# A change to a kernel

A Trainium2 kernel in raw Bass. Each change is traced through the code before it is run; then its result is given, and at the end why.

## The inputs

From the reference program:

~~~python
D_MODEL = 1024
BATCH = 1
SEQ = 1024
DEPTH = 1
DEC_BATCH = 8
DEC_SEQ = 1
PAST_LEN = 1024
PAGE_SIZE = 128
HEAD_DIM = 64
H_FOX = 6
H_SB = 6
FOX_W = H_FOX * HEAD_DIM
SB_W = H_SB * HEAD_DIM
D_LRU = D_MODEL - FOX_W - SB_W
LRU_BLOCKS = 4
LRU_BW = D_LRU // LRU_BLOCKS
LRU_C = 8.0
LRU_CONV = 4
D_FF = 2816
FFN_CONV = 3
Q_BLOCK = 128
DN_ALPHA = (2 * DEPTH) ** 0.25
DN_BETA = (8 * DEPTH) ** -0.25
LN_EPS = 1e-5
FGATE_BIAS = 3.0
IN_SIZES = (FOX_W, FOX_W, FOX_W, H_FOX, SB_W, SB_W, SB_W, D_LRU, D_LRU)
IN_SCALES = (1.0, 1.0, DN_BETA, 1.0, 1.0, 1.0, DN_BETA, 1.0, 1.0)
IN_SPLITS = tuple(int(v) for v in np.cumsum(IN_SIZES)[:-1])
kernel_name = "hybrid_fox_sb_rglru_step"
~~~

The reference program's inputs, by name, type and shape:

~~~text
x_prompt: float32 [1, 1024, 1024]
x_sample: float32 [8, 1, 1024]
cache_fox_k: float32 [1, 80, 128, 6, 64]
cache_fox_v: float32 [1, 80, 128, 6, 64]
cache_fox_logf: float32 [1, 80, 128, 6]
cache_sb_k: float32 [1, 80, 128, 6, 64]
cache_sb_v: float32 [1, 80, 128, 6, 64]
state_lru_h: float32 [1, 8, 256]
state_lru_conv: float32 [1, 8, 3, 256]
state_ffn_conv: float32 [1, 8, 2, 2816]
page_table: int32 [8, 8]
c_prompt: float32 [1, 1024]
c_sample: float32 [8, 1024]
w_ada: float32 [1, 1024, 6144]
b_ada: float32 [1, 6144]
w_in: float32 [1, 1024, 2822]
b_fgate: float32 [1, 6]
w_lru_conv: float32 [1, 4, 256]
b_lru_conv: float32 [1, 256]
w_rgate: float32 [1, 4, 64, 64]
b_rgate: float32 [1, 256]
w_igate: float32 [1, 4, 64, 64]
b_igate: float32 [1, 256]
lru_lambda: float32 [1, 256]
w_out: float32 [1, 1024, 1024]
ln1_g: float32 [1, 1024]
ln1_b: float32 [1, 1024]
w_up: float32 [1, 1024, 5632]
w_ffn_conv: float32 [1, 3, 2816]
b_ffn_conv: float32 [1, 2816]
w_down: float32 [1, 2816, 1024]
ln2_g: float32 [1, 1024]
ln2_b: float32 [1, 1024]
~~~

## The kernel

This version passes the check below. Parts that the changes do not touch are left out, as marked.

~~~python
import concourse.bass as bass
from concourse import mybir
from concourse.alu_op_type import AluOpType as ALU
from contextlib import ExitStack
F32 = mybir.dt.float32
F32R = mybir.dt.float32r
I32 = mybir.dt.int32
ACT = mybir.ActivationFunctionType
AX = mybir.AxisListType
ds = bass.ds
P = 128
def hybrid_step(nc, i, o):
    SEQ, D = i["x_prompt"].shape[1:]
    NB = i["x_sample"].shape[0]
    TOK = SEQ + NB
    NCH = 3
    CH = TOK // NCH
    KT = D // P
    TT = SEQ // P
    HD = i["cache_fox_k"].shape[4]
    H = i["cache_fox_k"].shape[3]
    W = H * HD
    WT = W // P
# ... lines 24 to 37 left out
    with ExitStack() as ctx:
# ... lines 39 to 44 left out
        f_scr = nc.dram_tensor("f_scr", [2, H, SEQ], F32).ap()
        sq_scr = nc.dram_tensor("sq_scr", [NB, 2 * W], F32).ap()
        mix_scr = nc.dram_tensor("mix_scr", [2 * (W // P), P, SEQ], F32).ap()
        ps = ctx.enter_context(nc.psum_tensor("ps", [P, 8, 512], F32))
        psA, psB, psT = ps[:, 0:3], ps[:, 3:6], ps[:, 6:8]
        proj_ps = (psA, psB)
        ps_val, ps_dense = psB[:, 1], psB[:, 2]
        ident = sb("ident", [P, P])
# ... lines 53 to 61 left out
        w_hi = sb("w_hi", [P, 2, KT, P], F32R)
# ... lines 63 to 82 left out
        R48 = NB * H
# ... lines 84 to 119 left out
        tok = sbA("tok", [P, 2, TT, P])
# ... lines 121 to 135 left out
        z_fox = scores[:, 0].rearrange("p k b h -> p k (b h)")
# ... lines 137 to 154 left out
        pt = raw_flat.rearrange("p (u e n) -> p u e n", u=2, e=2)
# ... lines 156 to 227 left out
        s_pm = sem("s_pm")
# ... lines 229 to 236 left out
        t_m = sem("t_m")
        t_e = sem("t_e")
# ... lines 239 to 257 left out
        g_wh = sem("g_wh")
# ... lines 259 to 262 left out
        o_ev = sem("o_ev")
# ... lines 264 to 309 left out
        NP2 = 2 * WT
        IN_TILES = [("q", 0), ("q", 1), ("q", 2), ("f", 0), ("k", 0), ("v", 0),
# ... lines 312 to 319 left out
        NIN = len(IN_TILES)
        assert sum(PHASES) == NIN and WT == 3 and TT == 8
        PRE = NCH * PHASES[0]
# ... lines 323 to 334 left out
        UNITS = [(t, qb, c) for t in range(NP2) for qb in range(TT) for c in range(qb // 4 + 1)]
        NU = len(UNITS)
# ... lines 337 to 355 left out
        def pr_before(u):
            mine = set(halves(u))
            old = [v for v in range(u) if mine & set(halves(v))]
            return old[-1] if old else None
        SLOT_DENSE = {}
        SPLIT_AT = {}
        at = PRE
# ... lines 363 to 380 left out
        TURN = {}
# ... lines 382 to 395 left out
        SB_Z = SB_K + 14
        V_AT = SB_Z + 4
        G0, G1 = LATE + 5, LATE + 14
        AFTER = {16: "bias", 18: "kf", 19: "peak", 21: "level", 24: "own", 26: "vf", SB_Z + 2: "tail",
# ... lines 400 to 412 left out
        JOB = {u: u for u in range(PRE)}
        at = PRE
# ... lines 415 to 438 left out
        DENSE_END = JOB[NCH * NIN - 1] + 1
        def y_bank(n):
            return (psT[:, 0:2], psB[:, 1:3])[n % 2]
        SPANS = [(0, 3 * P), (5 * P, TOK), (3 * P, 5 * P)]
        TILES = [(0, 1, 2), (5, 6, 7, TT), (3, 4)]
        ORDER = [tt for tiles in TILES for tt in tiles]
        AT = {tt: n for n, tt in enumerate(ORDER)}
# ... lines 446 to 453 stand in the diff
        def tok_cols(tt):
            return slice(tt * P, tt * P + P) if tt < TT else slice(SEQ, TOK)
# ... lines 456 to 466 stand in the diff
        def out_bank(c, m):
            return EARLY[c, m] if (c, m) in EARLY else mm_bank(m)
        def h2_bank(n):
            return psA[:, 1 + n % 2] if n < 2 * KT else psT[:, n % 2]
# ... lines 471 to 494 left out
        def _(sp):
# ... lines 496 to 500 left out
            def ada_load(n, slot, free):
                sp.wait_ge(s_amm, free)
                sp.dma_start(w_ada1[:, slot], w_ada[:, :, ds(ADA_COL[n] * 512, 512)]).then_inc(s_al[slot], 16)
# ... lines 504 to 532 left out
            def f_load(t):
                for par in range(2):
                    r0 = 64 * par + 32 * (t % 2)
                    src = f_scr[:, 2 * t + par]
                    sp.dma_start(f_rq[r0:r0 + 2].bitcast(F32), src).then_inc(s_fl, 16)
                    sp.dma_start(f_rk[r0 + 2:r0 + 4].bitcast(F32), src).then_inc(s_fl, 16)
            def pages_of(first, step):
                return [sp.value_load(table[0:1, ds(first + x * step, 1)], min_val=0, max_val=NPOOL - 1) for x in range(4)]
            def page_load(pool, half, x, page):
                sp.dma_start(k_page[:, half, x, 0:W], pool[ds(page, 1)].rearrange("a t w -> (a t) w")).then_inc(s_kl[half], 16)
            def k_pages(b, kind):
                r = NB * kind + b
                for half in range(2):
                    pages = pages_of(b * NPG + NPG // 2 * half, 1)
                    sp.wait_ge(s_kf[half], r + 1)
# ... lines 548 to 556 left out
            def v_pages(n, pages):
                following = None
                for kind in range(2):
                    if n:
                        sp.wait_ge(s_pm, JOB[("fv%d", "sv%d")[kind] % (n - 1)] + 1)
# ... lines 562 to 578 left out
            sp.dma_start(o["p_fox_logf"][0, 0].rearrange("(t p) h -> p t h", p=P), lg_out[:, 0:TT]).then_inc(s_lo_, 16)
            sp.dma_start(o["s_fox_logf"][0, :, 0], lg_out[0:NB, TT]).then_inc(s_lo_, 16)
# ... lines 581 to 624 left out
            for c in range(3):
                nf = min(8, FT - 8 * c)
                sp.wait_ge(y_f, 2 * c + 2)
                src, cols = ffn_rows[c][:, 0:nf], slice(8 * c * P, (8 * c + nf) * P)
# ... lines 629 to 685 left out
        def _(dve):
# ... lines 687 to 689 left out
            nc.vector.scalar_tensor_tensor(out=c_rows, in0=c_rows, scalar=1.0, in1=c_half,
                                           op0=ALU.add, op1=ALU.mult).then_inc(s_csil, 1)
# ... lines 692 to 699 left out
            nc.vector.tensor_copy(cT[:, :, 0:NC], psT[:, 0, 0:KT * NC].rearrange("p (k c) -> p k c", c=NC)).then_inc(s_vte, 1)
            dve.wait_ge(s_vt, 2)
            nc.vector.tensor_copy(vecT[:, 0:NVA + NVB + NVC], psT[:, 1, 0:NVA + NVB + NVC]).then_inc(s_vte, 1)
            nc.vector.tensor_copy(vecT[:, A_SFC:A_SFC + NVD], psT[:, 0, 0:NVD]).then_inc(s_vte, 1)
            dve.wait_ge(s_vte, 3)
            def mod_evict(n, chunk, bank):
                dve.wait_ge(s_atr, n + 1)
                rows = bank.rearrange("p (k c) -> p k c", c=NC)
                nc.vector.tensor_tensor(modT[:, ds(4 * chunk, 4)], rows, vecT[:, ds(4 * chunk, 4)].rearrange("p (k c) -> p k c", c=1).to_broadcast([P, 4, NC]),
                                        ALU.add).then_inc(s_aev, 1)
            V = nc.vector
            def split(n):
                slot, cols = n % 2, H if IN_TILES[n][0] == "f" else P
                dve.wait_ge(s_wl[slot], 16 * (n // 2 + 1))
                if n >= 2:
                    dve.wait_ge(s_pm, JOB[NCH * (n - 1) - 1] + 1)
                V.tensor_copy(w_hi[:, slot, :, 0:cols], w_raw[:, slot, :, 0:cols]).then_inc(s_whi, 1)
# ... lines 717 to 719 left out
            def mod_pair(fh):
# ... lines 721 to 726 left out
                nc.vector.tensor_scalar(modT[:, k], modT[:, k], 1.0, None, ALU.add).then_inc(s_one, 1)
# ... lines 728 to 738 left out
            nc.vector.tensor_tensor(hs_full[:], psB[:, 2, 0:KT * NB].rearrange("p (k b) -> p k b", b=NB), modT[:, KT:2 * KT, 1:NC], ALU.mult).then_inc(s_hs, 1)
            dve.wait_ge(s_hs, 1)
            nc.vector.tensor_tensor(hs_full[:], hs_full[:], modT[:, 0:KT, 1:NC], ALU.add).then_inc(s_hs, 1)
            dve.wait_ge(s_hs, 2)
            nc.vector.tensor_copy(acts_hi[:, :, SEQ:TOK], hs_full[:]).then_inc(s_hs, 1)
            dve.wait_ge(s_hs, 3)
            nc.vector.tensor_tensor(acts_lo[:, :, SEQ:TOK], hs_full[:], acts_hi[:, :, SEQ:TOK].bitcast(F32), ALU.subtract).then_inc(s_hs, 1)
            V.memset(smp_rows[0:NB, W:W + 1], 1.0)
            for half in range(2):
                V.memset(k_page[:, half, :, W:W + 1], 1.0).then_inc(s_kf[half], 1)
            dve.sem_inc(s_km, 4)
            def reduce(r):
                kind, b, half = r // (2 * NB), r // 2 % NB, r % 2
                pages = k_page[:, half, :, 0:W]
                dve.wait_ge(s_ql, 16 * (r // 2 + 1))
                dve.wait_ge(s_kl[half], 64 * (r // 2 + 1))
                V.tensor_tensor(pages, pages, q_row[:].rearrange("p (a w) -> p a w", a=1).to_broadcast([P, NPG // 2, W]), ALU.mult).then_inc(s_km, 1)
                dve.wait_ge(s_km, r + 5)
                V.tensor_reduce(scores[:, kind, NPG // 2 * half:NPG // 2 * half + NPG // 2, b],
                                pages.rearrange("p a (h d) -> p a h d", d=HD), AX.X, ALU.add).then_inc(s_kf[half], 1)
# ... lines 759 to 801 left out
            V.tensor_scalar(modT[:, 4 * KT:5 * KT], modT[:, 4 * KT:5 * KT], 1.0, None, ALU.add).then_inc(s_one, 1)
            dve.wait_ge(s_fp, 1)
            V.tensor_copy(lg_out[:, 0:TT], ps_val[:, 0:TT * H].rearrange("p (t h) -> p t h", h=H))
            V.tensor_copy(lg_out[0:NB, TT], ps_val[0:NB, TT * H:TT * H + H]).then_inc(s_fp, 1)
            def take_scores(u):
                t, qb, c = UNITS[u]
# ... lines 808 to 814 stand in the diff
                    last = V.tensor_scalar(pr[:, halves(u)[hd], 0:n], score_bank(u)[:, hd, 0:n], -1.0, f_min[:, r, hd, 0:1] if c else None,
                                           ALU.mult, ALU.min, accum_out=f_min[:, r, hd, c:c + 1])
                last.then_inc(f_m, 1)
            def normalise(u):
# ... lines 819 to 822 left out
                for hd in range(2):
                    last = V.tensor_scalar(probs_of(u, hd), probs_of(u, hd), f_inv[:, x % 4, hd:hd + 1], None, ALU.mult)
                last.then_inc(f_n, 1)
            def break_stick(u):
# ... lines 827 to 833 left out
                for hd in range(2):
                    dve.wait_ge(b_s, 2 * x + hd + 1)
# ... lines 836 to 850 left out
            def emptied(name, ins):
                ins.then_inc(s_pe, 1)
                dve.wait_ge(s_pe, JOB[name] + 1)
            def over_pages(ap, n=R48):
                return ap.rearrange("p (a n) -> p a n", a=1).to_broadcast([ap.shape[0], NPG, n])
            def set_up():
# ... lines 857 to 866 left out
                dstep(V.tensor_tensor(d_spread[:], lg_smp[:].rearrange("p (b a) -> p b a", a=1).to_broadcast([H, NB, H]),
                                      ident[0:H, 0:H].rearrange("p (a h) -> p a h", a=1).to_broadcast([H, NB, H]), ALU.mult))
# ... lines 869 to 871 left out
            def later_pages(out, src):
                dstep(V.memset(out[:, NPG - 1], 0.0))
                for p in reversed(range(NPG - 1)):
                    dstep(V.tensor_tensor(out[:, p], out[:, p + 1], src[:, p + 1], ALU.add))
# ... lines 876 to 882 stand in the diff
                    DV["sums"] = dd
                if g == 17:
                    for half in range(2):
                        dve.wait_ge(s_kf[half], NB + 1)
                    dve.wait_ge(s_pm, JOB["bias"] + 1)
                    emptied("bias", V.scalar_tensor_tensor(out=z_fox, in0=z_fox, scalar=SCALE,
                                                           in1=ps_dense[:, 0:NPG * R48].rearrange("p (k n) -> p k n", k=NPG), op0=ALU.mult, op1=ALU.add))
                    dstep(V.tensor_reduce(sums[:, 0], z_fox.rearrange("p k n -> p n k"), AX.X, ALU.max))
# ... lines 891 to 897 left out
                    DV["peak"] = dd
                if g == 20:
                    dve.wait_ge(s_pm, JOB["peak"] + 1)
                    V.tensor_copy(d_small[:, 1:2], ps_dense[0:R48, P:P + 1])
# ... lines 902 to 910 stand in the diff
                    DV["own"] = dd
                if g == 25:
                    dve.wait_ge(s_pm, JOB["own"] + 1)
                    emptied("own", V.tensor_copy(d_self[:], ps_dense[0:NB, 0:R48]))
                if g == SB_Z:
                    for half in range(2):
                        dve.wait_ge(s_kf[half], 2 * NB + 1)
# ... lines 918 to 924 left out
                    later_pages(sums, sp_pages)
                    DV["tail"] = dd
                if g == SB_Z + 3:
                    dve.wait_ge(s_pm, JOB["tail"] + 1)
# ... lines 929 to 934 stand in the diff
            def take_set(name):
                kind, n = "fs".index(name[0]), int(name[2:])
                dve.wait_ge(s_pm, JOB[name] + 1)
                if name[1] == "o":
                    heads = ps_dense[:, 0:WT * P].rearrange("p (v b c) -> p v b c", v=WT, c=32)[:, :, :, 0:H]
                    emptied(name, V.tensor_reduce(d_out[:, kind * WT:kind * WT + WT, n * 4:n * 4 + 4], heads, AX.X, ALU.add))
                    return
                cols = W + 1 - kind
                acc, new = d_acc[:, kind, 0:cols], ps_dense[:, 0:cols]
# ... lines 944 to 974 left out
            def lru_step(g):
# ... lines 976 to 979 left out
                for t, at in enumerate((G0, G1)):
# ... lines 981 to 985 left out
                    if g == at + 2:
                        dve.wait_ge(s_pe, JOB["r%d2" % t] + 1)
                        rstep(V.tensor_scalar(r, r, r_c[:, 2, t:t + 1], 0.0, ALU.mult, ALU.min))
                        RV["log", t] = rd
                    if g == at + 3:
                        dve.wait_ge(s_pe, JOB["i%d2" % t] + 1)
# ... lines 992 to 1014 left out
            def mix_low(n):
                t, qb, c = UNITS[HALVES[n]]
                half = slice(qb // 4 * 512, qb // 4 * 512 + 512)
# ... lines 1018 to 1021 left out
                V.tensor_tensor(acts_lo[:, t, half] if last else mix_lo[:], mix_lo[:].bitcast(F32), hi, ALU.subtract).then_inc(v_l, 1)
            def split_into(m, slot, round_, hi, lo, nk=KT):
                dve.wait_ge(g_wl[slot], 16 * round_)
                V.tensor_copy(hi, w_raw[:, slot, 0:nk]).then_inc(g_wh, 1)
                dve.wait_ge(g_wh, m + 1)
                V.tensor_tensor(lo, w_raw[:, slot, 0:nk], hi.bitcast(F32), ALU.subtract).then_inc(g_ws, 1)
            def g_split(m, slot, round_, nk=KT):
                dve.wait_ge(g_pm, m + 1)
                split_into(m, slot, round_, w_hi[:, slot, 0:nk], w_lo[:, slot, 0:nk], nk)
            dve.sem_inc(g_ws, 2)
            for g in range(NU + V_LAG):
# ... lines 1033 to 1036 left out
                    normalise(g - 1)
                if g == HALF_U:
                    dve.wait_ge(f_s, HALF_U)
                    V.memset(stick[:, :, SEQ:SEQ + 1], 1.0).then_inc(s_fz, 1)
                if g < HALF_U:
# ... lines 1042 to 1047 stand in the diff
                    break_stick(g)
# ... lines 1049 to 1057 stand in the diff
            mix_low(len(HALVES) - 1)
            dve.wait_ge(v_l, 2 * NP2)
            def col(ap):
                return ap.rearrange("p a n -> p (a n)")
            dve.wait_ge(s_mx, 16 * 2 * (NP2 - 1))
            dve.wait_ge(s_my, 32)
            dve.wait_ge(v_m, NU)
# ... lines 1065 to 1073 left out
            V.tensor_tensor(ln_f[:, 1], ln_f[:, 1], modT[:, 3 * KT:4 * KT, 0], ALU.add).then_inc(n_k, 1)
            def norm_rows(n, rows, src, sem_, sq, inc0):
# ... lines 1076 to 1082 left out
                V.tensor_scalar(st[:, 14:15], st[:, 13:14], EPS, None, ALU.add).then_inc(sem_, 1)
# ... lines 1084 to 1092 left out
            def sample_gates():
                dve.wait_ge(o_ev, (SAMPLED + 1) * KT)
                V.tensor_tensor(resT[:, :, SEQ:TOK], resT[:, :, SEQ:TOK], modT[:, 2 * KT:3 * KT, 1:NC], ALU.mult).then_inc(n_s, 1)
            def norm_tile(n, tt):
                if tt < TT:
                    dve.wait_ge(n_x[n % 2], 16 * (sum(1 for x in ORDER[:n] if x < TT and AT[x] % 2 == n % 2) + 1))
# ... lines 1099 to 1103 left out
                src = y_bank(n)[0:rows].rearrange("p a n -> p (a n)")
                V.scalar_tensor_tensor(out=x, in0=x, scalar=ALPHA, in1=src, op0=ALU.mult, op1=ALU.add).then_inc(n_r, 1)
# ... lines 1106 to 1117 left out
            def sample_norm():
# ... lines 1119 to 1122 left out
                V.tensor_tensor(hs2[:, 0], hs2[:, 0], over_b(vecT[:, A_L1B:A_L1B + KT]), ALU.add).then_inc(n_s, 1)
# ... lines 1124 to 1127 left out
                V.tensor_tensor(hs2[:, 1], hs2[:, 1], modT[:, 3 * KT:4 * KT, 1:NC], ALU.add).then_inc(n_s, 1)
                dve.wait_ge(n_s, 1 + 4)
                V.tensor_copy(acts_hi[:, :, SEQ:TOK], hs2[:, 1]).then_inc(n_s, 1)
                dve.wait_ge(n_s, 1 + 5)
                V.tensor_tensor(acts_lo[:, :, SEQ:TOK], hs2[:, 1], acts_hi[:, :, SEQ:TOK].bitcast(F32), ALU.subtract).then_inc(n_s, 1)
# ... lines 1133 to 1151 left out
            def conv(k, F):
                dve.wait_ge(g_ev[0], KT // 2 * (k + 1) + F + 2)
                V.tensor_scalar(u_c[:], u_a[:], wc(2, F), vecT[:, ds(A_BFC + F, 1)], ALU.mult, ALU.add).then_inc(u_d, 1)
                dve.wait_ge(u_d, 3 * F + 1)
                for n in (1, 0):
                    d = 2 - n
                    V.scalar_tensor_tensor(out=u_c[:, d:SEQ], in0=u_a[:, 0:SEQ - d], scalar=wc(n, F), in1=u_c[:, d:SEQ], op0=ALU.mult, op1=ALU.add)
                    V.scalar_tensor_tensor(out=u_c[:, SEQ:TOK], in0=sfc[:, :, n, ds(F, 1)].rearrange("p b a -> p (b a)"), scalar=wc(n, F),
                                           in1=u_c[:, SEQ:TOK], op0=ALU.mult, op1=ALU.add).then_inc(u_d, 1)
                    if n == 1:
                        dve.wait_ge(u_d, 3 * F + 2)
            def gated(k, f, F):
                dve.wait_ge(u_g_, F + 1)
                dve.wait_ge(g_pm, G_UP0[k] + 2 * f + 4)
                V.tensor_tensor(u_g[:].rearrange("p (c n) -> p c n", c=NCH), u_g[:].rearrange("p (c n) -> p c n", c=NCH),
                                psB[:, :, 0:CH], ALU.mult).then_inc(g_ev[1], 1)
# ... lines 1168 to 1180 left out
            def down(k, t, last):
                for j in range(2):
# ... lines 1183 to 1197 left out
                    V.tensor_tensor(acc[:, SEQ:TOK], acc[:, SEQ:TOK], g_tmp[:], ALU.add).then_inc(u_s, 1)
# ... lines 1199 to 1214 left out
            def down_add(c, m):
# ... lines 1216 to 1218 left out
                dve.wait_ge(o_pm, D_AT + n + 1)
                last = V.scalar_tensor_tensor(out=resT[:, m, a:b], in0=down_bank(n)[:, 0:b - a], scalar=modT[:, 5 * KT + m, 0:1],
                                              in1=resT[:, m, a:b], op0=ALU.mult, op1=ALU.add)
                if c == 0:
                    V.tensor_tensor(g_tmp[:], down_bank(n)[:, SEQ - a:TOK - a], modT[:, 5 * KT + m, 1:NC], ALU.mult).then_inc(o_ev, 1)
                    dve.wait_ge(o_ev, D_AT + n + 1)
                    V.tensor_tensor(resT[:, m, SEQ:TOK], resT[:, m, SEQ:TOK], g_tmp[:], ALU.add).then_inc(u_s, 1)
                    dve.wait_ge(u_s, KT * LASTG + m + 1)
                else:
                    last.then_inc(o_ev, 1)
# ... lines 1229 to 1235 left out
            def scale2(n):
                rows = P if DORDER[n] < TT else NB
                dve.wait_ge(y_n, n + 1)
                if n == 0:
                    dve.wait_ge(y_b, 48)
                V.tensor_tensor(y_tile[n % 3][0:rows], y_tile[n % 3][0:rows], ln2g[0:rows], ALU.mult).then_inc(y_g, 1)
# ... lines 1242 to 1248 left out
            def norm_last(n):
                at = 5 * n - (n - LAST_Y)
                bank, y, st = y_bank(n).rearrange("p a n -> p (a n)"), y_tile[n % 3], ln_st[:, n % 2]
# ... lines 1252 to 1258 left out
                V.tensor_scalar(st[:, 14:15], st[:, 13:14], EPS, None, ALU.add).then_inc(y_d, 1)
                dve.wait_ge(y_s[n % 3], 16 * (n // 3))
                V.scalar_tensor_tensor(out=y, in0=bank, scalar=st[:, 12:13], in1=ln2g, op0=ALU.subtract, op1=ALU.mult).then_inc(y_g, 1)
                dve.wait_ge(y_q, n + 1)
                V.reciprocal(st[:, 15:16], st[:, 14:15]).then_inc(y_d, 1)
# ... lines 1264 to 1274 stand in the diff
                    elif m % 2 == 0 and m and n < len(at):
                        scale2(at[n])
            for n in range(LAST_Y, len(DORDER)):
                norm_last(n)
        @block.scalar
        def _(act):
# ... lines 1281 to 1283 left out
            def load(dst, src):
                nonlocal small
                small += 16
                act.dma_start(dst, src).then_inc(s_small, 16)
            at = 0
            for name in ("b_ada", "w_lru_conv", "b_lru_conv", "b_rgate", "b_igate", "lru_lambda", "ln1_g", "ln1_b"):
                src = i[name]
                if len(src.shape) == 3:
                    src = src.rearrange("a b c -> a (b c)")
                src = src.rearrange("a (r p) -> (a r) p", p=P)
# ... lines 1294 to 1305 left out
            def mod_rows(n, slot, bank, reused=True):
# ... lines 1307 to 1309 left out
                nc.scalar.activation(ada_rows[:, slot], bank, ACT.Copy).then_inc(s_arow, 1)
# ... lines 1311 to 1327 left out
            def evict(u):
                n, c = divmod(u, NCH)
                kind, x = IN_TILES[n]
                a, b = c * CH, min(c * CH + CH, SEQ)
                bank = dense_bank(u)
                act.wait_ge(s_pm, JOB[u] + 1)
                if c == 0:
# ... lines 1335 to 1341 stand in the diff
                        act.wait_ge(s_fp, 2)
                        act.wait_ge(s_lo_, 32)
                    elif kind == "x" and x % 2 == 1:
                        act.wait_ge(r_d, RV["scan", 0])
                if kind == "f":
                    last = A.activation(lgT[:, a:a + CH], bank[0:H, 0:CH], ACT.Copy)
                elif kind == "x":
                    last = A.activation((XR_BUF, XG_BUF)[x % 2][x // 2][:, a:a + CH], bank[:, 0:CH], ACT.Copy)
# ... lines 1350 to 1357 left out
            def query_rows(kind, bank, done, count):
                if kind:
                    act.wait_ge(s_sq, 16)
                A.activation(smp_rows[0:NB, 0:W], bank[0:NB, 0:W], ACT.Copy).then_inc(done, 1)
                act.wait_ge(done, count)
                act.dma_start(sq_scr[:, kind * W:kind * W + W], smp_rows[0:NB, 0:W]).then_inc(s_sq, 16)
            ROWS = ("kf", "vf", "ks", "vs")
            def rows_out(name):
                n = ROWS.index(name)
                act.wait_ge(s_pm, JOB[name] + 1)
# ... lines 1368 to 1370 left out
                A.activation(smp_rows[0:NB, 0:W], ps_dense[0:NB, 0:W], ACT.Copy).then_inc(s_pe, 1)
                act.wait_ge(s_pe, JOB[name] + 1)
                act.dma_start(smps[name][0].rearrange("b t h d -> (b t) (h d)"), smp_rows[0:NB, 0:W]).then_inc(s_rows, 16)
            def lru_out():
                act.wait_ge(s_pm, JOB["lru"] + 1)
                act.wait_ge(s_rows, 16 * 4)
                A.activation(lru_rows, psA[0:RWS, 1, 0:DL], ACT.Copy).then_inc(s_pe, 1)
                act.wait_ge(s_pe, JOB["lru"] + 1)
                act.dma_start(o["p_lru_conv"][0, 0], lru_rows[0:3]).then_inc(s_lr, 16)
                act.dma_start(o["p_lru_h"][0], lru_rows[3:4]).then_inc(s_lr, 16)
                act.dma_start(o["s_lru_h"][0], lru_rows[4:4 + NB]).then_inc(s_lr, 16)
                act.dma_start(o["s_lru_conv"][0, :, 2], lru_rows[4 + NB:4 + 2 * NB]).then_inc(s_lr, 16)
            def gate(name):
# ... lines 1384 to 1390 stand in the diff
            def before_dense(g):
                if BEFORE.get(g, "f")[0] in "ri":
                    gate(BEFORE[g])
            def after_values(g):
                name = AFTER.get(g)
                if name in ROWS:
                    rows_out(name)
                elif name == "lru":
# ... lines 1399 to 1401 left out
            def decode_step(g):
                if g == 22:
                    act.wait_ge(s_pe, JOB["level"] + 1)
                    A.activation(z_fox, z_fox, ACT.Exp).then_inc(d_a, 1)
# ... lines 1406 to 1411 left out
                if g == SB_Z + 3:
                    act.wait_ge(s_pe, JOB["tail"] + 1)
                    A.activation(z_sb, z_sb, ACT.Exp).then_inc(d_a, 1)
            def lru_step(g):
# ... lines 1416 to 1429 left out
                        A.activation(XC_BUF[t], XC_BUF[t], ACT.Sqrt).then_inc(r_s, 1)
                if g == NU:
                    act.wait_ge(s_pe, DENSE_END)
                    A.activation(lru[:, 1:4:2], lru[:, 1:4:2], ACT.Gelu_apprx_tanh).then_inc(r_s, 1)
# ... lines 1434 to 1459 stand in the diff
                for hd in range(2):
                    last = A.activation(probs_of(u, hd), probs_of(u, hd), ACT.Exp, bias=f_min[:, x % 4, hd, c:c + 1], scale=-1.0,
                                        accum_out=f_sum[:, x % 4, hd:hd + 1])
                last.then_inc(f_e, 1)
            def odds(u):
                t, qb, c = UNITS[u]
# ... lines 1466 to 1472 stand in the diff
                    act.wait_ge(b_w, x - 1)
                elif x == 0:
                    act.wait_ge(s_fz, 2)
                at = SEQ - nk + 512 * c
                A.activation(stick[:, x % 2 * 2:x % 2 * 2 + 2, at:at + n], score_bank(u)[:, :, 0:n], ACT.Sigmoid, scale=-1.0).then_inc(b_z, 1)
            def take_values(u):
                t, qb, c = UNITS[u]
                act.wait_ge(v_m, u + 1)
                half = slice(qb // 4 * 512, qb // 4 * 512 + 512)
                hi = qT[:, t, half].bitcast(F32R) if u != HALVES[-1] else acts_hi[:, t, half]
                A.activation(hi, ps_val, ACT.Copy).then_inc(v_h, 1)
# ... lines 1484 to 1486 left out
                A.activation(mix_lo[:].bitcast(F32), ps_val, ACT.Copy).then_inc(v_e, 1)
# ... lines 1488 to 1511 left out
            for g in range(NU + V_LAG):
# ... lines 1513 to 1530 left out
                if g == UP + 2:
                    act.wait_ge(f_s, UP)
                    for par in range(2):
                        src = f_scr[:, 2 * (WT - 1) + par]
                        act.dma_start(f_rq[64 * par:64 * par + 2].bitcast(F32), src).then_inc(s_fl, 16)
                        act.dma_start(f_rk[64 * par + 2:64 * par + 4].bitcast(F32), src).then_inc(s_fl, 16)
# ... lines 1537 to 1540 left out
            def gate_evict(c, m):
# ... lines 1542 to 1546 left out
                A.activation(resT[:, m, a:b], out_bank(c, m)[:, 0:b - a], ACT.Identity, scale=modT[:, 2 * KT + m, 0:1]).then_inc(o_ev, 1)
# ... lines 1548 to 1552 left out
            def h2_evict(c, f):
# ... lines 1554 to 1556 left out
                bank = h2_bank(n)[:, 0:b - a]
# ... lines 1558 to 1560 left out
                A.activation(h2_full[:, n % 2, 0:b - a], bank, ACT.Identity, bias=ln_f[:, 1, f:f + 1], scale=ln_f[:, 0, f:f + 1]).then_inc(n_h, 1)
# ... lines 1562 to 1576 left out
            for k, gs in enumerate(GROUPS):
                with act.Fori(0, gs) as f:
# ... lines 1579 to 1582 left out
                    A.activation(u_a[:].rearrange("p (c n) -> p c n", c=NCH), psA[:, :, 0:CH], ACT.Copy).then_inc(g_ev[0], 1)
# ... lines 1584 to 1586 left out
            for c in range(3):
                nf = min(8, FT - 8 * c)
                act.wait_ge(y_f, 2 * c + 1)
                A.activation(ffn_rows[c][:, 0:nf].rearrange("r f n -> r (f n)"), psA[0:2 + NB, 1:3].rearrange("p a n -> p (a n)")[:, 0:nf * P],
                             ACT.Copy).then_inc(y_f, 1)
# ... lines 1592 to 1602 left out
        def _(pe):
# ... lines 1604 to 1667 left out
            def dense(u, ks=range(KT), ready=None):
# ... lines 1669 to 1671 left out
                if u >= PRE:
                    pe.wait_ge(s_pe, JOB[u])
                elif u >= 2:
                    pe.wait_ge(s_pe, u - 1)
                bank = dense_bank(u)
# ... lines 1677 to 1682 left out
                if ks[-1] == KT - 1:
                    last.then_inc(s_pm, 1)
            def ada_more(n, slot, round_):
                pe.wait_ge(s_al[slot], 16 * round_)
                pe.wait_ge(s_arow, n)
                ada(w_ada1[:, slot], psT[:, 0])
            def ada_more_turn(n, slot):
                pe.wait_ge(s_arow, n + 1)
                pe.wait_ge(s_aev, n)
                ada_turn(slot, psT[:, 1])
            def query_rows(kind, bank):
# ... lines 1694 to 1712 stand in the diff
                if (qb, c) == (0, 0):
                    pe.wait_ge(s_pe, tile_done("k", t))
                    if fox:
                        pe.wait_ge(s_fl, 128 if t < 2 else 192)
                if 2 <= u < HALF_U + 2:
                    pe.wait_ge(f_m, u - 1)
                elif u >= 2:
                    pe.wait_ge(b_z, u - HALF_U - 1)
                rows, keys = slice(qb * P, qb * P + P), slice(512 * c, 512 * c + n)
                bank = score_bank(u)
# ... lines 1723 to 1726 left out
                if fox:
                    for hd in range(2):
                        r = slice(64 * hd + 32 * (t % 2), 64 * hd + 32 * (t % 2) + 4)
                        last = nc.tensor.matmul(bank[:, hd, 0:n], f_rq[r, rows], f_rk[r, keys], start=False, stop=not diag,
                                                tile_position=(64 * hd + 32 * (t % 2), 0))
                if diag:
                    at = qb % 4 * P
                    for hd in range(2):
                        last = nc.tensor.matmul(bank[:, hd, at:at + P], ident_r[:], mk[:, 0 if fox else 1], start=False, stop=True)
                last.then_inc(f_s, 1)
            def turn(u):
                t, qb, c = UNITS[u]
                if t < WT:
# ... lines 1740 to 1755 stand in the diff
                    else:
                        pe.wait_ge(s_fp, 2)
                for b in range(width(u) // P):
                    kb = 4 * c + b
                    for hd in range(2):
                        r = slice(HD * hd, HD * hd + HD)
                        last = nc.tensor.matmul(ps_val[r, qb % 4 * P:qb % 4 * P + P], tok[:, t % 2, kb, r], pt[:, u % 2, hd, b * P:b * P + P],
# ... lines 1763 to 1780 left out
            def aux(name):
                pe.wait_ge(s_pe, JOB[name])
# ... lines 1783 to 1792 left out
                elif name == "level":
                    pe.wait_ge(d_d, DV["level"])
# ... lines 1795 to 1801 left out
                elif name == "lru":
                    pe.wait_ge(r_d, RV["scan", 1])
                    pe.wait_ge(b_z, NU - 2 - HALF_U + 1)
# ... lines 1805 to 1818 left out
                last.then_inc(s_pm, 1)
# ... lines 1820 to 1824 left out
            for u in range(PRE):
# ... lines 1826 to 1838 left out
                if u == NCH * 3:
                    pe.wait_ge(s_pe, NCH * 3)
                    query_rows(0, ps_val).then_inc(s_vt, 1)
                if u == NCH * 5:
# ... lines 1843 to 1846 left out
                    nc.tensor.transpose(ps_val[0:NB, TT * H:TT * H + H], lgT[:, SEQ:TOK], ident[0:H, 0:H]).then_inc(s_fp, 1)
# ... lines 1848 to 1859 left out
            def out_early(g):
                if g == NU - 2:
                    pe.wait_ge(s_pe, NJOB - 1)
                    pe.wait_ge(s_mx, 16 * 2 * (NP2 - 1))
                    pe.wait_ge(o_l, 2)
                elif g == NU:
                    pe.wait_ge(b_z, NU - HALF_U)
# ... lines 1867 to 1892 left out
            def g_project(m, half, round_, hi, lo, nk=KT, gated_=None):
                pe.wait_ge(g_ws, m + 3)
                pe.wait_ge(g_ev[half], round_)
# ... lines 1896 to 1908 left out
            def out_project(c, m):
# ... lines 1910 to 1912 left out
                if n >= 2:
                    pe.wait_ge(o_ev, n - 1)
                out_mms(c, m, range(2 * WT - 1, KT) if (c, m) in EARLY else range(KT)).then_inc(o_pm, 1)
                if c == 2 and m < 2:
                    pe.wait_ge(o_pm, n + 1)
                    pe.sem_inc(g_pm, 1)
            def rows1(n):
                if n >= 2:
                    pe.wait_ge(n_r, 6 * (n - 2) + 1)
                if n == 1:
                    pe.wait_ge(o_ev, KT + 2)
# ... lines 1924 to 1935 left out
            def first_up(half, c, ks=range(KT), by_k=False):
                pe.wait_ge(g_ws, KT + half + 3)
# ... lines 1938 to 1944 left out
            for c in range(1, 3):
                at = [AT[tt] for tt in TILES[c - 1]]
                for m in range(KT):
                    out_project(c, m)
                    if 1 <= m <= len(at):
                        if m == 1:
                            pe.wait_ge(o_ev, KT * c)
# ... lines 1952 to 1956 left out
                    if c == 2 and m == 5:
                        pe.wait_ge(n_r, 6 * (AT[TT] + 1))
# ... lines 1959 to 1961 left out
            pe.wait_ge(o_ev, 3 * KT)
# ... lines 1963 to 1975 left out
            for half in range(2):
                first_up(half, 1, by_k=half == 0).then_inc(g_pm, 1)
            pe.sem_inc(g_ev[0], KT // 2 + 1)
            pe.sem_inc(g_ev[1], KT // 2 + 1)
# ... lines 1980 to 2010 left out
                    down_mms(0, m, range(gs - 1, gs))
            def down_project(c, m):
                n = c * KT + m
                if c == 0:
# ... lines 2015 to 2022 stand in the diff
                    pe.wait_ge(y_n, n - 1)
                to_rows(n, DORDER[n], resT).then_inc(y_t, 1)
            down_first()
            for m in range(2, KT):
# ... lines 2027 to 2034 left out
            for c in range(1, ND):
                at = [DAT[tt] for tt in DTILES[c - 1]]
                for m in range(KT):
                    down_project(c, m)
                    if m == 1:
                        pe.wait_ge(o_ev, D_AT + KT * c)
# ... lines 2041 to 2045 left out
            pe.wait_ge(o_ev, D_AT + KT * ND)
# ... lines 2047 to 2052 left out
def _out_shapes(a):
    d, b, s = a["w_in"].shape[0], a["x_prompt"].shape[0], a["x_prompt"].shape[1]
    nb = a["x_sample"].shape[0]
    h, hd = a["cache_fox_k"].shape[3:]
# ... lines 2057 to 2063 left out
def kernel(**inputs):
# ... lines 2065 to 2069 left out
    ins = {n: nc.dram_tensor(f"in_{n}", arrays[f"in_{n}"].shape, mybir.dt.from_np(arrays[f"in_{n}"].dtype), kind="ExternalInput").ap()
# ... lines 2071 to 2076 left out
~~~

## The check

Each version is built for the chip and then run in the instruction-level simulator with its race detector on. The run must end, and the outputs must be finite and agree with the reference within bounds. A version can fail by a data race, a semaphore race, a deadlock, NaN or inf, wrong values, a read of memory that it has not written, or a refusal by the build. The simulator fills memory that was never written with NaN and refuses most reads of bytes that still belong to an earlier tile.

## Change 1, to the kernel above

~~~diff
--- before.py
+++ after.py
@@ -446,8 +446,8 @@
         SAMPLED = 1
         D_AT = 3 * KT
         H2_AT = [(), (), (), (), (), (0, 1, 2), (3, 4, 5), (6, 7)]
-        DSPANS = [(6 * P, TOK), (0, 2 * P), (2 * P, 4 * P), (4 * P, 6 * P)]
-        DTILES = [(6, 7, TT), (0, 1), (2, 3), (4, 5)]
+        DSPANS = [(5 * P, TOK), (0, 3 * P), (3 * P, 5 * P)]
+        DTILES = [(5, 6, 7, TT), (0, 1, 2), (3, 4)]
         DORDER = [tt for tiles in DTILES for tt in tiles]
         DAT = {tt: n for n, tt in enumerate(DORDER)}
         ND, LAST_Y = len(DSPANS), len(DORDER) - 2
@@ -456,11 +456,7 @@
         def mm_bank(m):
             return (psA, psB)[m % 2][:, 0]
         def down_bank(n):
-            return mm_bank(n) if n < KT else (psA[:, 0], psB[:, 0], psA[:, 1], psA[:, 2])[n % 4]
-        def down_before(n):
-            if n < KT:
-                return n - 2
-            return {0: KT - 2, 1: KT - 1}.get(n - KT, n - 4)
+            return (psA[:, 0], psB[:, 0], psT[:, 0], psT[:, 1])[n % 4] if n < KT else (psA[:, 0], psB[:, 0], psA[:, 1], psA[:, 2])[n % 4]
         EARLY = {(1, 1): psB[:, 2], (0, 0): psA[:, 0], (0, 1): psB[:, 0], (1, 0): psA[:, 2]}
         EARLY_K = range(2 * WT - 1)
         EARLY_AT = {NU - 2: [(1, 1)], NU: [(0, 0), (0, 1)], NU + V_LAG - 1: [(1, 0)]}
@@ -808,7 +804,7 @@
                 r, n = step_of(u) % 4, width(u)
                 dve.wait_ge(f_s, u + 1)
                 if pr_before(u) is not None:
-                    dve.wait_ge(t_m, TURN["u", pr_before(u)] + 1)
+                    dve.wait_ge(t_m, 2 * TURN["u", pr_before(u)] + 2)
                 if c:
                     dve.wait_ge(f_m, u)
                 for hd in range(2):
@@ -876,7 +872,7 @@
             def decode_step(g):
                 if g == 2:
                     set_up()
-                if g == 15:
+                if g == 13:
                     dve.wait_ge(s_lf, 16 * NB * NPG)
                     later_pages(sums, lf_flat.rearrange("p (k n) -> p k n", k=NPG))
                     dstep(V.tensor_tensor(sums[0:H], sums[0:H], over_pages(d_spread[:].rearrange("p b h -> p (b h)")), ALU.add))
@@ -902,9 +898,6 @@
                     emptied("peak", V.tensor_reduce(d_small[:, 0:1], ps_dense[0:R48, 0:P + 1], AX.X, ALU.max, negate=True))
                     dstep(V.tensor_scalar(d_diag[:], ident[0:R48, 0:R48], d_small[:, 0:1], None, ALU.mult))
                     DV["level"] = dd
-                if g == 22:
-                    dve.wait_ge(s_pm, JOB["level"] + 1)
-                    emptied("level", V.tensor_tensor(z_fox, z_fox, over_pages(ps_dense[:, 0:R48]), ALU.add))
                 if g == 23:
                     dve.wait_ge(d_a, 2)
                     dstep(V.tensor_scalar(d_diag[:], ident[0:R48, 0:R48], d_small[:, 2:3], None, ALU.mult))
@@ -929,6 +922,9 @@
                     emptied("tail", V.tensor_tensor(z_sb, z_sb, ps_dense[:, 0:NPG * R48].rearrange("p (k n) -> p k n", k=NPG), ALU.subtract))
                 if BEFORE.get(g, "")[0:2] in ("fv", "fo"):
                     take_set(BEFORE[g])
+            def take_level():
+                dve.wait_ge(s_pm, JOB["level"] + 1)
+                emptied("level", V.tensor_tensor(z_fox, z_fox, over_pages(ps_dense[:, 0:R48]), ALU.add))
             def take_after(g):
                 if AFTER.get(g, "")[0:2] in ("sv", "so"):
                     take_set(AFTER[g])
@@ -1042,6 +1038,8 @@
                     take_scores(g)
                 for n in SPLIT_AT.get(g, ()):
                     split(n)
+                if AFTER.get(g) == "level":
+                    take_level()
                 for r in RED_AT.get(g, ()):
                     reduce(r)
                 if HALF_U <= g < NU and ends(g):
@@ -1049,9 +1047,10 @@
                 else:
                     take_after(g)
                 lru_step(g)
-                if NU - 4 <= g < NU - 2:
-                    g_split(g - NU + 4, g - NU + 4, 1)
-                if g == NU - 3:
+                if g == NU - 5:
+                    dve.wait_ge(s_pm, DENSE_END)
+                    for m in range(2):
+                        g_split(m, m, 1)
                     V.tensor_copy(acts_hi[:, 0:2 * WT, SEQ:TOK], d_out[:]).then_inc(o_l, 1)
                     dve.wait_ge(o_l, 1)
                     V.tensor_tensor(acts_lo[:, 0:2 * WT, SEQ:TOK], d_out[:], acts_hi[:, 0:2 * WT, SEQ:TOK].bitcast(F32), ALU.subtract).then_inc(o_l, 1)
@@ -1264,11 +1263,12 @@
                 dve.wait_ge(y_d, at + 4)
                 dve.wait_ge(y_g, n + 1)
                 V.scalar_tensor_tensor(out=y, in0=y, scalar=st[:, 15:16], in1=ln2b, op0=ALU.mult, op1=ALU.add).then_inc(y_z, 1)
-            scaled = 0
             for c in range(1, ND):
                 at = [DAT[tt] for tt in DTILES[c - 1]]
                 for m in range(KT):
                     down_add(c, m)
+                    if m == 0 and c == 2:
+                        scale2(DAT[DTILES[0][3]])
                     n = (m - 1) // 2
                     if m % 2 == 1 and n < len(at):
                         norm2(at[n])
@@ -1335,7 +1335,7 @@
                     if (kind, x) == ("v", 0):
                         act.wait_ge(s_atr, ADA_N)
                     elif kind == "v":
-                        act.wait_ge(t_m, TURN["v", x - 1] + 1)
+                        act.wait_ge(t_m, 2 * TURN["v", x - 1] + 2)
                     elif kind == "k" and x >= 2:
                         act.wait_ge(f_s, UP * (x - 1))
                     elif kind == "q" and x >= WT:
@@ -1384,7 +1384,7 @@
                 g, t, c = "ri".index(name[0]), int(name[1]), int(name[2])
                 act.wait_ge(s_pm, JOB[name] + 1)
                 if (g, t, c) == (0, 1, 0):
-                    act.wait_ge(t_m, TURN["v", NP2 - 1] + 1)
+                    act.wait_ge(t_m, 2 * TURN["v", NP2 - 1] + 2)
                 at = (A_BR, A_BI)[g] + t
                 A.activation((RG_BUF, IG_BUF)[g][t][:, c * CH:c * CH + CH], ps_dense[:, 0:CH], ACT.Sigmoid,
                              bias=vecT[:, at:at + 1]).then_inc(s_pe, 1)
@@ -1434,26 +1434,31 @@
             stored = 0
             def to_tokens(kind, x):
                 nonlocal stored
-                n = TURN[kind, x]
+                n = 2 * TURN[kind, x]
                 act.wait_ge(t_m, n + 1)
                 if kind == "s":
                     query_rows(1, psT[:, 0], t_e, n + 1)
+                    act.sem_inc(t_e, 1)
                     return
                 slot = 1 if (kind, x) == ("k", 0) else x % 2
                 if kind == "k" and x >= 2:
                     act.wait_ge(v_m, UP * (x - 1))
                 if x >= 1:
                     act.wait_ge(s_so, 16 * stored)
-                A.activation(tok[:, slot].rearrange("p (a t) n -> p a (t n)", a=2), psT, ACT.Copy).then_inc(t_e, 1)
-                act.wait_ge(t_e, n + 1)
+                for half in range(2):
+                    if half:
+                        act.wait_ge(t_m, n + 2)
+                    A.activation(tok[:, slot, half * TT // 2:(half + 1) * TT // 2].rearrange("p t n -> p (t n)"), psT[:, half], ACT.Copy).then_inc(t_e, 1)
+                act.wait_ge(t_e, n + 2)
                 act.dma_start(toks[kind, x // WT][:, :, x % WT * P:x % WT * P + P], tok[:, slot]).then_inc(s_so, 16)
                 stored += 1
             def take_turned(u):
                 n = width(u)
-                act.wait_ge(t_m, TURN["u", u] + 1)
                 if u >= 2:
                     act.wait_ge(v_m, u - 1)
-                A.activation(pt[:, u % 2, :, 0:n], psT[:, :, 0:n], ACT.Copy).then_inc(t_e, 1)
+                for hd in range(2):
+                    act.wait_ge(t_m, 2 * TURN["u", u] + hd + 1)
+                    A.activation(pt[:, u % 2, hd, 0:n], psT[:, hd, 0:n], ACT.Copy).then_inc(t_e, 1)
             def exponentials(u):
                 x, c = step_of(u), UNITS[u][2]
                 act.wait_ge(f_m, u + 1)
@@ -1466,7 +1471,7 @@
                 x, n = step_of(u) - WT * TT, width(u)
                 nk = (qb + 1) * P
                 act.wait_ge(f_s, u + 1)
-                act.wait_ge(t_m, TURN["u", pr_before(u)] + 1)
+                act.wait_ge(t_m, 2 * TURN["u", pr_before(u)] + 2)
                 a, b = halves(u)
                 A.activation(pr[:, a:b + 1:b - a, 0:n], score_bank(u)[:, :, 0:n], ACT.Sigmoid)
                 if c == 0 and x >= 2:
@@ -1694,19 +1699,24 @@
                 for t in range(WT):
                     last = nc.tensor.transpose(bank[0:NB, t * P:(t + 1) * P], smpT[:, WT * kind + t], ident[:])
                 return last
-            def turn_free(n):
+            def turn_free(n, bank):
                 if n:
-                    pe.wait_ge(t_e, n)
+                    pe.wait_ge(t_e, 2 * n - 1 + bank)
             def to_tokens(kind, x):
-                turn_free(TURN[kind, x])
+                turn_free(TURN[kind, x], 0)
                 pe.wait_ge(s_pe, tile_done(*((kind, x) if kind != "s" else ("q", NP2 - 1))))
                 if kind == "s":
-                    query_rows(1, psT[:, 0]).then_inc(t_m, 1)
+                    query_rows(1, psT[:, 0]).then_inc(t_m, 2)
+                    turn_free(TURN[kind, x], 1)
                     return
                 src = kT[:, x % 2] if kind == "k" else vT
-                for q in range(TT):
-                    last = nc.tensor.transpose(psT[:, q // 4, q % 4 * P:q % 4 * P + P], src[:, q * P:(q + 1) * P], ident[:])
-                last.then_inc(t_m, 1)
+                for half in range(2):
+                    if half:
+                        turn_free(TURN[kind, x], 1)
+                    for q in range(TT // 2):
+                        at = half * TT // 2 + q
+                        last = nc.tensor.transpose(psT[:, half, q * P:q * P + P], src[:, at * P:(at + 1) * P], ident[:])
+                    last.then_inc(t_m, 1)
             def scores_of(u):
                 t, qb, c = UNITS[u]
                 n, fox = width(u), t < WT
@@ -1740,16 +1750,16 @@
                     pe.wait_ge(f_n, step_of(u) + 1)
                 else:
                     pe.wait_ge(b_w, step_of(u) - WT * TT + 1)
-                turn_free(TURN["u", u])
                 for hd in range(2):
+                    turn_free(TURN["u", u], hd)
                     for b in range(width(u) // P):
                         last = nc.tensor.transpose(psT[:, hd, b * P:b * P + P], pr[:, halves(u)[hd], b * P:b * P + P], ident[:])
-                last.then_inc(t_m, 1)
+                    last.then_inc(t_m, 1)
             def values(u):
                 t, qb, c = UNITS[u]
-                pe.wait_ge(t_e, TURN["u", u] + 1)
+                pe.wait_ge(t_e, 2 * TURN["u", u] + 2)
                 if (qb, c) == (0, 0):
-                    pe.wait_ge(t_e, TURN["v", t] + 1)
+                    pe.wait_ge(t_e, 2 * TURN["v", t] + 2)
                 if qb % 4 == 0 and c == 0:
                     if t or qb:
                         pe.wait_ge(v_e, 2 * t + qb // 4)
@@ -2015,8 +2025,8 @@
                     pe.wait_ge(g_ws, G_DN0[-1] + m + 3)
                 if n == KT + 2:
                     pe.wait_ge(y_f, 6)
-                if n not in (KT + 2, KT + 3):
-                    pe.wait_ge(o_ev, D_AT + down_before(n) + 1)
+                elif n >= 4:
+                    pe.wait_ge(o_ev, D_AT + n - 3)
                 down_mms(c, m)
             def rows2(n):
                 if n >= 2:
~~~

### Trace

1. The diff in order:
 - DSPANS/DTILES go from four spans to three.
 - `down_bank` is redefined and `down_before` removed (psA, psB, psT).
 - Waits on `t_m` and `t_e` change from turn counts to two per turn (psT, pr, vT, tok, pt).
 - The sums step moves from g 15 to 13.
 - "level" leaves `decode_step(22)` for `take_level` at the end of its own turn.
 - `g_split` and the `d_out` copy move to `g == NU - 5` behind `s_pm >= DENSE_END`.
 - `scale2` gains a call.
 - ACT `to_tokens` and `take_turned` copy one psT bank at a time.
 - PE `turn_free` takes a bank.
 - The down projection's PE waits change.

2. Spans. P = 128 and TOK = 1032. The widths are 1032 - 640 = 392, 384 and 256, each at most 512 fp32, so each fits one bank. DORDER is 5, 6, 7, TT, 0, 1, 2, 3, 4, and LAST_Y = 7. The sample slice `SEQ - a:TOK - a` is 384:392, inside the first bank. These shapes hold.

3. Down banks. For n = 0..7 they are A0, B0, T0, T1, A0, B0, T0, T1. For n = 8..15 they are A0, B0, A1, A2, and so on. The wait `elif n >= 4: o_ev, D_AT + n - 3` says that n - 4 has been evicted.
 - n = 4 needs D_AT + 1, and A0 was last used by n = 0.
 - n = 8 needs D_AT + 5, and A0 was last used by n = 4. n = 9 is the same with B0.
 - n = 10 takes A1 and waits `y_f >= 6`, the last ACT copy out of psA 1:3. n = 11 takes A2 and inherits that wait by PE order.
 - n = 12 waits D_AT + 9, and A0 was last used by n = 8. n = 14 waits D_AT + 11, covering n = 10.
 - n = 23 waits D_AT + 20, covering n = 19.
 The reuse is closed.

4. Could n = 2 or 3 overwrite psT while an older reader runs? Neither has an `o_ev` wait. The earlier down evictions precede the last group's `gated` on the DVE, and the DVE queue is FIFO. The PE's own waits before `down_first` are left out. Nothing printed shows a live reader of psT there.

5. psT against `y_bank`. `rows2` writes psT for even tiles. At m == 1 of c = 1 the PE waits `o_ev >= D_AT + 8`, so n = 6 and 7 have left T0 and T1. Later down matmuls use only A0, B0, A1 and A2, while `y_bank` uses psT or B1:3. No bank is shared.

6. `norm2`/`scale2` order. In c = 1, m = 1, 3, 5, 7 give `norm2` of 0..3, and m = 2, 4, 6 give `scale2` of 0..2. In c = 2, m = 0 calls `scale2(DAT[TT]) = scale2(3)`; then m = 1, 3, 5 give `norm2` of 4..6 and m = 2, 4, 6 give `scale2` of 4..6. `norm_last` handles 7 and 8. Each tile is scaled once and in order, so `y_g` counts still equal n + 1.

7. Turn counters. Turn n raises `t_m` to 2n + 1 and then 2n + 2, and ACT raises `t_e` likewise. `turn_free(n, 0)` waits 2n - 1, which is bank 0 of turn n - 1 copied; `turn_free(n, 1)` waits 2n. For n = 0 there is no wait, as before. For n = 5 the waits are 9 and 10, and turn 4 supplies exactly 9 and 10.

8. The "s" turn. PE adds 2 to `t_m` after one group. ACT waits 2n + 1, copies psT bank 0 with an increment to 2n + 1, waits for that value, issues the DMA, and its `sem_inc` gives 2n + 2. The next turn's bank 0 waits 2n + 1, the copy itself. Could another increment meet that wait? All `t_e` increments come from ACT and all `t_m` increments from PE, each in order, so none does.

9. Token copies. `half * TT // 2` is 0 or 4, so `tok[:, slot, 0:4]` and `4:8` flatten to 512 columns against `psT[:, half]`. The transposes put `at` = 0..3 in bank 0 and 4..7 in bank 1, so the layout is unchanged. The DMA follows `t_e >= n + 2`, with n already doubled. Right values.

10. Probability turns. `take_turned` copies bank hd after `2 * TURN + hd + 1`, and `values` waits `2 * TURN + 2`, both copies. Writers over `pr` and `vT` wait for both `t_m` increments. PE writes one bank while ACT may read the other. The Trainium skill's PSUM page says that accesses to different banks are clean, so this is no collision.

11. The level move. AFTER[21] is "level". 64-free PE's level job needs `DV["level"]` and emptied earlier jobs. Does it need a reduce or `lru_step` from the same turn? Its printed waits are `s_pe` and `d_d`, so it does not. ACT's Exp at g = 22 still waits for `JOB["level"] + 1`. No cycle appears.

12. Sums at g = 13. `set_up` ran at g = 2, and the step waits for every `s_lf` load. `DV["sums"]` is reached earlier, before the bias job at 16. Aliases of `sums` and the order of the `lf` loads are left out.

13. The block at NU - 5. UNITS gives 12 per t, so NU = 72 and the block runs at g = 67, after `take_after(67)`. `acts_hi[..., SEQ:TOK]` and `w_hi` are dense operands, and `s_pm >= DENSE_END` proves that all dense matmuls are over. The next question is whether the last "so" set has filled `d_out` by 67, and whether the last dense job and the initial `g_pm` increments come by PE g = 67. The tables LATE, SB_K and SLOT_DENSE are left out. Both splits stay in order m = 0, 1, and `o_l` still counts 2 for `out_early` at 70. The printed lines show no failure.

14. Weighing. The counters, banks and tile order all close on paper. The riskiest new access is the write of `acts_hi` and `w_hi` at g = 67, closed against dense readers by the `DENSE_END` wait. What remains is the unseen schedule, where a late last job would mean a hang or an incomplete `d_out`. The forecast is that the run completes and agrees.

Verdict before the run: it passes the check (chance of passing: 77 in 100).

### Result

The version passed the check. It also gave the right result on a Trainium2 chip.

## Why change 1 passed

A near version failed with a data race:

~~~text
RaceCondition: Single-core race (core 0)
WRITE(w_hi) without proper synchronization with prior op READ(w_hi) which is PE instruction #3217, but this WRITE is only synchronized with PE instructions through #3215.
Prior Instruction I-10427 :  PE Matmult out=[dt.float32@ps_set+2560:[[4096, 128], [1, 344]]] in=[dt.float32r@acts_lo_set+688:[[8256, 128], [1, 344]], dt.float32r@w_hi_set:[[2048, 128], [1, 128]]] start_tensor_calc=False stop_tensor_calc=False tile_size=(128, 128) tile_position=(0, 0) 
Current Instruction I-3515 : DVE TensorCopy wait:S[g_wl0]>=16 out=[dt.float32r@w_hi_set:[[2048, 128], [1, 1024]]] in=[dt.float32@w_raw_set:[[4096, 128], [1, 1024]]]  update:S[g_wh]++1
~~~

From that version to this one:

~~~diff
--- before.py
+++ after.py
@@ -1049,4 +1049,5 @@
                 lru_step(g)
                 if g == NU - 5:
+                    dve.wait_ge(s_pm, DENSE_END)
                     for m in range(2):
                         g_split(m, m, 1)
~~~

The riskiest edit is the block moved to `g == NU - 5`. UNITS holds 72 entries, so this is g = 67. There `g_split` waits for `g_pm`, and `split_into` waits for `g_wl[slot]`, then overwrites `w_hi`. In the near version those waits did not show that the projection matmuls had finished reading `w_hi`. The message names the pair: PE matmult I-10427, instruction #3217, reads `w_hi_set` with `acts_lo_set+688`, and DVE TensorCopy I-3515 writes `w_hi_set` while synchronized only through #3215. Offset 688 is 2 * 344, the third chunk. Output offset 2560 is 5 * 512, the bank of `ps_dense`.

The only line between the versions is `dve.wait_ge(s_pm, DENSE_END)`. `DENSE_END` is `JOB[NCH * NIN - 1] + 1`, and a dense job increments `s_pm` on its last matmul, so the wait covers #3217. It stands before both splits and the `acts_hi` and `acts_lo` sample writes. The rule comes from the code and the message: a load-complete semaphore does not order a write against the PE's older read, unless the engine that issued the load had waited for that read. The trn2 run agrees. The near version was not run on a chip; its missing order is a real hazard there, since the Trainium skill's overview calls the engines unsynchronized. What ordered the splits in the earlier kernel at `NU - 4` is in lines left out.

The trace in hindsight. The forecast was right. Step 13 decided it: it placed the moved block at g = 67 and closed the `w_hi` overwrite with the `DENSE_END` wait, exactly what the near version lacks. Step 1 misplaces one call: the diff puts `take_level` in the middle of the DVE's turn, before the reduces, `take_after` and `lru_step`, not at its end; step 11 has the right place. Step 13's "after `take_after(67)`" is not shown: the printed call is in the `else` of `if HALF_U <= g < NU and ends(g)`, unit 67 is (5, 5, 1), the last chunk of its row block, and `ends` is left out, so the turn may run `break_stick(67)` instead, whose body is partly left out. Neither point touches the verdict. Steps 4, 12 and 13 rested partly on left-out lines: the waits before `down_first`, the aliases of `sums`, and the job schedule. The pass settles, for this program, the open doubts about a late last dense job, a hang at g = 67 and an incomplete `d_out`. Recounted: `turn_free(5, 0)` is 9 and `turn_free(5, 1)` is 10; down job 23 waits `D_AT + 20`, covering job 19; tile 3 is scaled at m = 0 of c = 2.

To carry over. When a DVE refill of a matmul weight buffer moves to an earlier turn, check that a wait on PE completion, by the DVE or by an engine whose later signal the DVE waits for, covers the last matmul reading the old weights; the wait for the new load does not, unless the engine that issued the load had waited for that matmul.
